# A change to a kernel

A Trainium2 kernel in raw Bass. Each change is traced through the code before it is run; then its result is given, and at the end why.

## The inputs

From the reference program:

~~~python
D_MODEL = 2048
BATCH = 1
SEQ = 256
DEPTH = 2
CHUNK = 64
N_MIXERS = 3
EPS = 1e-6
DA_HEAD_DIM = 128
DA_HEADS = D_MODEL // (2 * DA_HEAD_DIM)
DA_VALUE_DIM = 2 * DA_HEAD_DIM
Q_BLOCK = 128
S5_GROUP = 16
S5_GROUPS = D_MODEL // S5_GROUP
S5_STATE = 64
S5_DT_MIN = 0.001
S5_DT_MAX = 0.1
RET_QK_DIM = 256
RET_HEADS = D_MODEL // RET_QK_DIM
RET_V_DIM = 2 * RET_QK_DIM
ROPE_BASE = 10000.0
D_FF = 4 * D_MODEL
N_A = (DEPTH + N_MIXERS - 1) // N_MIXERS
N_B = (DEPTH + N_MIXERS - 2) // N_MIXERS
N_C = DEPTH // N_MIXERS
F32 = jnp.float32
DEPTH_2 = 1
FOX_HEAD_DIM = 128
FOX_WIDTH = D_MODEL // 2
FOX_HEADS = FOX_WIDTH // FOX_HEAD_DIM
RWKV_HEAD_DIM = 64
RWKV_WIDTH = D_MODEL // 2
RWKV_HEADS = RWKV_WIDTH // RWKV_HEAD_DIM
DECAY_LORA = max(32, int(round(D_MODEL ** 0.5 * 1.8 / 32)) * 32)
AAA_LORA = max(32, int(round(D_MODEL ** 0.5 * 1.8 / 32)) * 32)
RMS_EPS = 1e-6
GN_EPS = 64e-5
L2_EPS = 1e-12
FOX_COLS = sum(FOX_SIZES)
RWKV_COLS = sum(RWKV_SIZES)
def setup_inputs(seed=0):
    out = dict(first_inputs(seed))
    for name, value in second_inputs(seed + 1).items():
        if name != "x":
            out[name + "_2"] = value
    return out
def setup_inputs(seed=0):
    import zlib
    import numpy as np
    out = dict(_drawn_inputs(seed))
    spreads = {}
    factors = {'a_subln': 3.411,
     'b_a_re': 64.0,
     'b_a_im': 30.12,
     'b_log_dt': 36.576,
     'b_b_re': 41.192,
     'b_b_im': 44.288,
     'b_c_re': 42.984,
     'b_c_im': 45.912,
     'fox_forget_bias_2': 21.92,
     'rwkv_w2_2': 4.965,
     'rwkv_a0_2': 5.784,
     'rwkv_r_k_2': 3.746,
     'rwkv_ln_w_2': 4.389,
     'rwkv_ln_b_2': 8.0}
    for name, (base, spread) in spreads.items():
        noise = np.random.default_rng([zlib.crc32(name.encode()), seed]).standard_normal(out[name].shape)
        drawn = base * np.exp(spread * noise) if base else spread * noise
        out[name] = __import__('jax').numpy.asarray(drawn.astype(out[name].dtype))
    for name, factor in factors.items():
        out[name] = (out[name] * factor).astype(out[name].dtype)
    return out
~~~

## The kernel

This version passes the check below. Parts that the changes do not touch are left out, as marked.

~~~python
import math
from contextlib import ExitStack
import concourse.bass as bass
from concourse import mybir
F32 = mybir.dt.float32
F32R = mybir.dt.float32r
U16 = mybir.dt.uint16
ALU = mybir.AluOpType
ACT = mybir.ActivationFunctionType
AX = mybir.AxisListType.X
P = 128
S = 256
MT = S // P
D = 2048
KT = D // P
NW = 512
UK = 2
UNITS = KT // UK
HALF = UNITS // 2
SLOTS = (3, 6, 8)
DA_SLOTS = (2, 4, 6)
RAW = 4
SPLIT = 4
QT = D // NW
GROUPS = KT // 2
FB = 4
EPS = 1e-6
NEG = -1.0e30
DA_HEADS = 8
DA_HD = 128
DA_VD = 256
DA_ITEMS = DA_HEADS * MT
LAMBDA_INIT = 0.8 - 0.6 * math.exp(-0.3 * 0)
H1 = D // 2
F_HD = 128
F_HEADS = H1 // F_HD
F_ITEMS = F_HEADS * MT
F_SCALE = F_HD ** -0.5
R_HD = 64
R_HEADS = H1 // R_HD
R_PAIRS = R_HEADS // 2
LORA = 96
LC = F_HEADS + 2 * LORA
GN_EPS = 64e-5
L2_EPS = 1e-12
NEG_DECAY = -math.exp(-0.5)
TC = 64
LEVELS = 5
A_BANKS = [(2, 0, 6, 4), (0, 2, 6, 4)]
ENTERED = [(1,), (0, 1)]
MOVED = [1, 0]
S5_C = 16
S5_P = 64
S5_GROUPS = D // S5_C
S5_PAIRS = S5_GROUPS // 2
TWO_PI_A = 6.28125
TWO_PI_B = 8117.0 / 2 ** 22
TWO_PI_C = 2 * math.pi - TWO_PI_A - TWO_PI_B
ROUND = 1.5 * 2 ** 23
PI_BELOW = 3.1415925
S5_STEPS = 41
S5_PHASES = 35
S5_L = 4
GLU_FIRST = (0, 4, 1, 5, 2, 6, 3, 7)
S5_N = S // S5_L
S5_B = 16
S5_HP = S5_PAIRS // 2
S5_BASE = S5_STEPS + 6
S5_HIGH = 72 + 1
S5_TURNED = S5_HIGH + 54
S5_CHOSEN = S5_TURNED + 7
S5_CLEAR = S5_CHOSEN + 1
S5_POWERS = [S5_BASE + 25, S5_BASE + 53]
S5_KERNELS = [S5_BASE + 28, S5_BASE + 56]
# ... lines 75 to 81 stand in the diff
class Steps:
    def __init__(self, names):
        self.value = {name: i + 1 for i, name in enumerate(names)}
        assert len(self.value) == len(names)
        self.passed = 0
    def __getitem__(self, name):
        return self.value[name]
    def mark(self, sem, ins, *name):
        self.passed += 1
        assert self.value[name] == self.passed, (name, self.passed, self.value[name])
        ins.then_inc(sem, 1)
def da_groups():
    names = []
    for w in range(DA_HEADS // 2):
        if w:
            names += [("p", 4 * w - 4 + l) for l in range(4)]
        if w == DA_HEADS // 2 - 1:
            names += [("q", w, g) for g in range(2)] + [("k", w, g) for g in range(2)]
        if w:
            names += [("o", 2 * w - 2 + e) for e in range(2)]
    names += [("p", DA_ITEMS - 4 + l) for l in range(4)]
    names += [("o", DA_HEADS - 2 + e) for e in range(2)]
    return {name: n for n, name in enumerate(names)}
def da_steps():
    pe, act, dve = [], [], []
    for j in range(DA_HEADS // 2):
        for n in range(7):
            i = 4 * j + n
            sums, scores = [("sum", i - 3)] * (n >= 3), [("score", i)] * (n < 4)
            pe += scores + sums if j == DA_HEADS // 2 - 1 else sums + scores
            if n >= 3:
                act += [("out", i - 3), ("sq", i - 3)]
            if n < 4:
                act += [("exp", i, 0), ("exp", i, 1)]
            if 1 <= n <= 4:
                dve += [("rs", i - 1), ("c1", i - 1), ("e1", i - 1), ("prob", i - 1)]
            if n < 4:
                dve += ([("low", i)] if i % 2 else []) + [("mask", i), ("max", i), ("nmax", i)]
        act += [("std", j)]
        dve += [("rstd", j)] + [("norm", 4 * j + n) for n in range(4)]
    return pe, act, dve
def fox_steps():
    pe = [("shift", 0), ("cum",), ("lT",)]
    act = [("lo", 0), ("lo", 1), ("fe",), ("fl",), ("tanh",), ("lT",), ("nc",)]
    dve = [("bias", 0), ("bias", 1), ("abs",), ("min",), ("lmul", 0), ("ladd", 0), ("lmul", 1), ("ladd", 1), ("lf",), ("ncl",)]
    for n in range(F_ITEMS + 3):
        sums, turns, probs, scores = n >= 3, 2 <= n <= F_ITEMS + 1, 1 <= n <= F_ITEMS, n < F_ITEMS
        pe += [("fv", n - 3)] * sums + [("ft", n - 2)] * turns + [("fs", n)] * scores
        act += [("fv", n - 3)] * sums + [("ft", n - 2)] * turns + [("fe", n)] * scores
        dve += [("fr", n - 1), ("fp", n - 1)] * probs
        dve += ([("fc", n)] * (n % 2) + [("fm", n), ("fx", n), ("fn", n)]) * scores
    act += [("sz", 0), ("sz", 1)]
    for m in range(MT):
        dve += [("oz", m), ("og", m)]
    return pe, act, dve
def rwkv_steps():
    pe, act, dve = [], [], [("one",)]
    for m in range(MT):
        pe += [("lin", m), ("cum", m), ("tot", m)] + [("T", m, i) for i in range(8)]
        act += [("decay",)] * (m == 0) + [("sigw", m), ("sgH", m), ("siga", m)]
        act += [("sz", i) for i in range(MT)] * (m == 0) + [("sqrt", m)]
        act += [("E2", m), ("E1", m), ("E0", m), ("E3", m), ("lam", m)] + [("T", m, i) for i in range(8)]
        dve += [("kk0", m), ("kk2", m), ("kks", m), ("sgL", m), ("ka", m), ("k'", m)]
        dve += [("kkm", m), ("kkr", m), ("kk", m), ("b", m), ("sum", m, 0), ("sum", m, 1), ("bo0", m), ("bo1", m), ("bon", m)]
        dve += [("kkh", m), ("rh", m), ("bh", m), ("kh", m), ("bt", m), ("kt", m)]
        dve += [("zz", i) for i in range(MT)] * (m == 0)
    ends = [[(name, m) for name in ("mu", "nm", "yc", "y2", "vs", "sr", "yn", "yw", "ob")] for m in range(MT)]
    early = {2: ends[0][0:2], 3: ends[0][2:3], 4: ends[0][3:4], 5: ends[0][4:5]}
    for m in range(MT):
        pe += [("A", m, j) for j in range(4)] + [("L", m), ("AV", m)]
        act += [("AV", m, e) for e in range(2)]
        dve += [("A", m, j, e) for j in range(4) for e in range(2)]
        dve += [(name, m, k) for k in range(2) for name in ("gi", "x0", "xi")] + [("xt", m, k) for k in range(2)]
        for lv in range(1, LEVELS + 2):
            for k in range(2):
                pe += [("G", m, lv, k)] if lv <= LEVELS else []
                pe += [("H", m, lv, k)]
                dve += [("Q", m, lv, k, i) for i in range(2)] if lv <= LEVELS else []
                dve += early[lv] if m and k and lv in early else []
                dve += [("bv", 0)] * (m == 0 and (lv, k) == (2, 1)) + [("tb", 0)] * (m == 0 and (lv, k) == (4, 1))
# ... lines 162 to 190 left out
class Tally:
    def __init__(self):
# ... lines 193 to 203 left out
        self.missed = 0
        self.mlps = 0
def build(nc, I, out):
    with ExitStack() as ctx:
# ... lines 208 to 506 left out
        def _(sp):
# ... lines 508 to 529 left out
            def stream_mlp(w1, w2, lead, tail=None):
                c0, blocks = t.chunk, FB if t.mlps else FIRST
# ... lines 532 to 538 left out
                for b in range(FB):
# ... lines 540 to 546 left out
                    for v in range(4):
                        for p in range(UNITS):
                            if v < 2 and p == HALF and b < blocks:
                                turn_halves(b, v + 2)
                            if tail and b == FB - 1 and v == 3 and p in (3, 5):
# ... lines 552 to 555 left out
                t.chunk += 8 * FB
# ... lines 557 to 634 left out
            last = (t.chunk + 8 * FB - 4) * UNITS + SPLIT
# ... lines 636 to 678 left out
        def _(pool):
# ... lines 680 to 895 left out
            def halves_of_words():
                f0 = SECOND_FILL - 8 * FB
                for b in range(FB):
                    for c in range(4):
# ... lines 900 to 905 left out
                        pool.wait_ge(turned_in[c], 16 * (FIRST + b))
# ... lines 907 to 1002 left out
        def _(pe):
# ... lines 1004 to 1065 left out
            def mlp(after=None, tail=False):
# ... lines 1067 to 1070 left out
                def paired(b, after, by_pe):
                    c, fill = b * 8 + (c0 + 4), b * 8 + (f0 + 4)
                    for p, (h, j) in enumerate(PAIRED):
# ... lines 1074 to 1077 left out
                        if p == UNITS and after:
                            after(4)
# ... lines 1080 to 1095 left out
                    if after:
                        after(5)
                def block_of(b, first=None, after=None, by_pe=False):
                    for c in range(4):
                        product(b * 8 + (c0 + c), b * 8 + (f0 + c), c % 2, xH, xL, first=first if c == 0 else None,
                                mid=(lambda: turned(b, c - 1)) if by_pe and c else None)
                        if after:
                            after(c)
                    paired(b, after, by_pe)
                    for c in range(2, 4):
                        product(b * 8 + (c0 + 4 + c), b * 8 + (f0 + 4 + c), c % 2, hH, hL)
                        if after:
                            after(4 + c)
                block_of(0, lead_first, after)
                if after:
                    for b in range(1, FB):
                        block_of(b, after=lambda c: after(8 * b + c), by_pe=b >= FIRST)
                else:
                    with pe.Fori(1, FB - 1 if tail else FB) as b:
                        block_of(b)
                t.chunk += 8 * FB
                t.fill += 8 * FB
                t.group += 8 * FB
                if tail:
                    lead_begins()
                    block_of(FB - 1)
# ... lines 1122 to 1258 left out
            mlp(after=s5_turns)
# ... lines 1260 to 1721 left out
        def _(act):
# ... lines 1723 to 1775 left out
            def high(n, nh, bank, dst):
                act.wait_ge(group_done, n + 1 - t.missed)
# ... lines 1778 to 1797 left out
            def lead_begins():
                t.lead = t.group
                t.group += GROUPS
                t.missed += 2 * (QT - 1) if t.norm else 0
# ... lines 1802 to 1809 left out
                        high(t.lead + g, None, g % 2, xH[:, 2 * g:2 * g + 2])
            def lead_square(q, count=1):
                if q == QT - 1:
                    nc.scalar.activation(small[:, 103 + t.norm:104 + t.norm], eps, ACT.Sqrt)
                if q:
                    act.wait_ge(sumsq_done, MT * (QT * (t.norm - 1) + q))
                for m in range(MT):
                    nc.scalar.activation(wk[m][:].rearrange("p a s -> p (a s)"), X[:, m, q * NW:(q + 1) * NW], ACT.Square,
                                         accum_out=ssq[:, m, q:q + 1]).then_inc(sumsq_done, 1)
            def lead_root():
                act.wait_ge(ssum_done, t.norm)
                nc.scalar.activation(std, ss, ACT.Sqrt, bias=eps, scale=1.0 / D).then_inc(std_done, 1)
            def lead_ends(ready):
                split(t.chunk, 1, units=(4, 5))
                lead_high(3)
                split(t.chunk, 1, units=(6, 7))
                ready(3)
                lead_square(3)
                lead_root()
            def mlp(after=None, ready=added, tail=False):
                lead_ends(ready)
                c0, f0, q0, n0 = t.chunk, t.fill, t.square, t.mlps * FIRST
                g0 = t.group
                def block_of(b, after=None, entry=False, tail=False, by_pe=False):
                    def turned_by_pe(c):
                        for g in range(2):
                            high(b * 8 + (g0 + 2 * c + g), None, g, hH[:, 4 * c + 2 * g:4 * c + 2 * g + 2])
                    def turned(c):
                        act.wait_ge(turned_in[c], b * 16 + 16 * (n0 + 1))
                        for g in range(2):
                            two = slice(4 * c + 2 * g, 4 * c + 2 * g + 2)
                            nc.scalar.copy(hH[:, two], hT[:, two]).then_inc(group_high, 1)
                    def halves(c):
                        n = 4 * b + c
                        if n:
                            act.wait_ge(first_out[(n - 1) % 4], 16 * ((n - 1) // 4 + 1))
                        for m in range(MT):
                            act.wait_ge(acc_free, b * 16 + (2 * (f0 + c) + 5 + m))
                            nc.scalar.copy(halved_rows[:, m], halves_of(stg[:, 0, m])).then_inc(halved_first, 1)
                        act.wait_ge(halved_first, MT * (n + 1))
                        act.dma_start(by_token(plane_dram[c]), halved_rows).then_inc(first_out[c], 16)
                    for c in range(8):
                        if after and not by_pe and 1 <= c <= 4:
                            split(b * 8 + (c0 + c), 1, units=(4,))
                            halves(c - 1)
                            split(b * 8 + (c0 + c), 1, units=(5, 6, 7))
                        elif c or not entry:
                            split(b * 8 + (c0 + c), 1)
                        if by_pe and 1 <= c <= 4:
                            turned_by_pe(c - 1)
                        if tail and c >= 6:
                            for q in (0, 1) if c == 6 else (2,):
                                added(q)
                                lead_square(q)
                        last = after and b == FB - 1 and c == 7
                        split(b * 8 + (c0 + c + 1), 0, units=(0, 1, 2) if last else None)
                        if tail and c >= 6:
                            for q in (0, 1) if c == 6 else (2,):
                                lead_high(q)
                        if c < 4:
                            if not after and (c or not entry):
                                act.wait_ge(halved, b * (4 * MT) + MT * c)
                            done(b * 8 + (c0 + c))
                            for m in range(MT):
                                nc.scalar.activation(stg[:, 0, m], acc[c % 2][m][:], ACT.Relu).then_inc(relu_done, 1)
                        if not by_pe and 1 <= c <= 4:
                            turned(c - 1)
                        if after:
                            after(c)
                block_of(0, after, entry=True)
                if after:
                    for b in range(1, FB):
                        if b == FIRST:
                            t.missed += 8 * FIRST
                        block_of(b, after=lambda c: after(8 * b + c), by_pe=b >= FIRST)
                else:
                    with act.Fori(1, FB - 1 if tail else FB) as b:
                        block_of(b)
                t.chunk += 8 * FB
                t.fill += 8 * FB
                t.group += 8 * FB
                t.square += 8 * FB
                t.x_ready = 4 + 2 * t.fill
                t.missed += 0 if after else 8 * FB
                t.mlps += 1
                if tail:
                    lead_begins()
                    block_of(FB - 1, tail=True)
            act.dma_start(gain[0:1, 0:NW], I["norm_mix"][0:1, 0:NW]).then_inc(gain_first[0], 16)
            act.wait_ge(const_b, 3)
            act.dma_start(lamv[:], I["a_lambda"].rearrange("o a d -> o (a d)").broadcast_to([P, 4 * DA_HD])).then_inc(lam_in, 16)
            act.dma_start(subg[:], I["a_subln"].broadcast_to([P, DA_VD])).then_inc(lam_in, 16)
            lead_begins()
            lead_high(0)
            split(0, 0, units=(0,))
            for q in range(1, QT):
                split(0, 0, units=(q,))
                lead_high(q)
            g0 = t.group
            def first_root(i):
                if i < 2:
                    for q in (2 * i, 2 * i + 1):
                        act.wait_ge(x_in[q], 16)
                        lead_square(q)
                if i == 2:
                    lead_root()
                if i == 3:
                    act.wait_ge(lam_step, 4)
                    nc.scalar.activation(lame, lams, ACT.Exp).then_inc(lam_exp, 1)
            def qk_turned(w, kind):
                for g in range(2):
                    act.wait_ge(group_done, g0 + DG["qk"[kind], w, g] + 1)
                    dst = (qT, kT)[kind]
                    k = 4 * w + 2 * g
                    nc.scalar.copy(dst[:, k:k + 2], tp[g][:]).then_inc(group_free, 1)
            def qkv_out(c):
                done(c)
                w, kind = c // 3, c % 3
                if c == 0:
                    act.wait_ge(scale_done, 1)
                for m in range(MT):
                    dst = stg[:, c % 2, m]
                    if kind == 2:
                        dst = va[:, m, w * NW:(w + 1) * NW]
                    elif w and m == 0:
                        act.wait_ge(qk_halved, MT * (2 * (w - 1) + 2 - kind))
                    nc.scalar.activation(dst, acc[c % 2][m][:], ACT.Copy, scale=rstd[:, m:m + 1]).then_inc(acc_free, 1)
            def exps(i):
                nk = (i % 2 + 1) * P
                act.wait_ge(d_dve, DDVE["nmax", i])
                for b in range(2):
                    e = ms[:, i % 2, b, 0:nk]
                    DACT.mark(d_act, nc.scalar.activation(e, e, ACT.Exp, bias=anm[:, i % 2, b:b + 1], scale=DA_HD ** -0.5,
                                                          accum_out=asum[:, i % 2, b:b + 1]), "exp", i, b)
            def turned_probs(i):
                act.wait_ge(group_done, g0 + DG["p", i] + 1)
                if i >= 2:
                    act.wait_ge(d_pe, DPE["sum", i - 2])
                nk = (i % 2 + 1) * P
                nc.scalar.copy(pT[:, i % 2].rearrange("p k q -> p (k q)")[:, 0:nk], tp[i % 2][:, 0, 0:nk]).then_inc(group_free, 1)
            def outs(i):
                h, qt = i // 2, i % 2
                act.wait_ge(d_pe, DPE["sum", i])
                o = oa[:, qt, h * DA_VD:(h + 1) * DA_VD]
                DACT.mark(d_act, nc.scalar.copy(o, tp[i % 2][:, 1]), "out", i)
                act.wait_ge(d_act, DACT["out", i])
                DACT.mark(d_act, nc.scalar.activation(osq[:], o, ACT.Square, accum_out=oss[:, i:i + 1]), "sq", i)
            def head_norm(j):
                four = slice(4 * j, 4 * j + 4)
                act.wait_ge(d_act, DACT["sq", 4 * j + 3])
                DACT.mark(d_act, nc.scalar.activation(ostd[:, four], oss[:, four], ACT.Sqrt, bias=eps, scale=1.0 / DA_VD), "std", j)
            def head_high(j):
                for h in (2 * j, 2 * j + 1):
                    high(g0 + DG["o", h], None, h % 2, hH[:, 2 * h:2 * h + 2])
            def items(j, n):
                if 3 <= n < 7:
                    outs(4 * j + n - 3)
                if 2 <= n < 6:
                    turned_probs(4 * j + n - 2)
                if n < 4:
                    exps(4 * j + n)
                if n == 7:
                    head_norm(j)
            def slot(c, i):
                w, kind = c // 3, c % 3
                if c == 0:
                    first_root(i)
# ... lines 1977 to 2041 left out
            mlp(after=s5_scalars)
# ... lines 2043 to 2079 left out
            def gelus(b):
# ... lines 2081 to 2085 left out
                if j >= 2:
                    act.wait_ge(group_done, n0 + j - 1 - t.missed)
# ... lines 2088 to 2092 left out
            for k in range(S5_B + 5):
# ... lines 2094 to 2104 left out
                if k >= 6 and k % 2 == 0:
                    j = (k - 6) // 2
                    act.wait_ge(group_done, n0 + j + 1 - t.missed)
# ... lines 2108 to 2361 left out
        def _(dve):
# ... lines 2363 to 2483 left out
            def mlp(after=None, tail=None):
# ... lines 2485 to 2489 left out
                assert not tail or f0 == SECOND_FILL - 8 * FB
                def block_of(b, after=None, entry=False, tail=None, by_pe=False):
# ... lines 2492 to 2500 left out
                    for c in range(8):
# ... lines 2502 to 2508 left out
                        last = after and b == FB - 1 and c == 7
# ... lines 2510 to 2525 left out
                        if after:
                            after(c)
                block_of(0, after, entry=True)
                if after:
                    for b in range(1, FB):
                        block_of(b, after=lambda c: after(8 * b + c), by_pe=b >= FIRST)
                else:
                    with dve.Fori(1, FB - 1 if tail else FB) as b:
                        block_of(b)
                t.chunk += 8 * FB
                t.fill += 8 * FB
                t.high += 8 * FB
                t.group += 8 * FB
                t.square += 8 * FB
                if tail:
                    lead_begins()
                    block_of(FB - 1, tail=tail)
# ... lines 2543 to 2800 left out
            mlp(after=s5_vectors)
# ... lines 2802 to 3290 left out
~~~

## The check

Each version is built for the chip and then run in the instruction-level simulator with its race detector on. The run must end, and the outputs must be finite and agree with the reference within bounds. A version can fail by a data race, a semaphore race, a deadlock, NaN or inf, wrong values, a read of memory that it has not written, or a refusal by the build. The simulator fills memory that was never written with NaN and refuses most reads of bytes that still belong to an earlier tile.

## Change 1, to the kernel above

~~~diff
--- before.py
+++ after.py
@@ -75,7 +75,7 @@
 MASK_STEPS = 61 + 2
 SECOND_FILL = 12 + 4 + 8 * FB + 8 + 8 * FB
 LEADS = (1, 3, 4)
-FIRST = FB - 1
+FIRST = FB
 MISSED = 8 * FIRST + 8 * FB + 3 * 2 * (QT - 1)
 PAIRED = [(h, j) for h in range(2) for j in range(6)] + [(h, j) for h in range(2) for j in (6, 7)]
 SECOND = PAIRED + [(c, j) for c in (2, 3) for j in range(UNITS)]
~~~

### Trace

1. The diff has one hunk. `FIRST` goes from `FB - 1` = 3 to `FB` = 4. Every user follows:
   - `MISSED` goes from 8*3 + 32 + 18 = 74 to 8*4 + 32 + 18 = 82.
   - The SP queue's `blocks` in `stream_mlp` changes.
   - The Pool wait `16 * (FIRST + b)` and ACT's `n0 = t.mlps * FIRST` change.
   - So do `by_pe=b >= FIRST` on PE, ACT and DVE, and ACT's `if b == FIRST: t.missed += 8 * FIRST`.

   No tile shape in the printed lines changes. The semaphores touched include `turned_in`, `first_out`, `halved_first`, `group_done` and `group_free`.

2. Do all queues agree on which blocks of the first MLP are turned by DMA? SP uses `blocks = FB if t.mlps else FIRST`, so at `t.mlps` = 0 `b < blocks` now holds for b = 0..3. PE, ACT and DVE loop `for b in range(1, FB)` with `by_pe=b >= FIRST`, so b = 1, 2, 3 all give False. Block 3 is therefore a DMA block on all four queues, and the choice is consistent.

3. Does ACT's path for block 3 have its counts? `turned(c)` waits for `turned_in[c]` at `b * 16 + 16 * (n0 + 1)`, which is 64 at b = 3, n0 = 0; four SP turns of 16 each reach it. `halves(c)` has n = 12 + c and waits for `first_out[(n - 1) % 4]` at 16 * ((n - 1) // 4 + 1). For n = 12 that is `first_out[3]` >= 48, given by blocks 0, 1 and 2. At n = 15, `halved_first` is awaited at 32, matching 16 units of two copies. These close on their own arithmetic.

4. Do the second MLP's bases move too? ACT has n0 = 1 * 4, so block 0 waits `turned_in[c]` >= 80, the fifth turn. Pool waits `16 * (FIRST + b)`, 64 at b = 0. Each is one increment of 16 above its old value, and SP now issues one more turn per c in the first MLP. The bases agree.

5. Which groups does `group_done` count? `high` waits `group_done` >= `n + 1 - t.missed`. A by-PE block calls `turned_by_pe`, which uses `high(b * 8 + (g0 + 2 * c + g), ...)`: eight group numbers per block, each with a real `group_done`. A DMA block uses `turned_in` instead, yet `t.group += 8 * FB` advances over all 32 numbers. `t.missed` must therefore grow by eight per DMA block. The ordinary MLP confirms this with `t.missed += 0 if after else 8 * FB`.

6. First MLP before the change, run by hand: b = 1, 2 add nothing; at b = 3 `b == FIRST` holds and `t.missed += 24`. Block 3 then waits for real groups. At the end `t.group` is up 32 and `t.missed` up 24, with eight real groups. This balances.

7. The same loop after the change: b takes 1, 2, 3 while FIRST is 4, so `if b == FIRST` is never true. The end line adds 0 because `after` is set. `t.group` rises by 32, `t.missed` by 0, and no MLP group is turned by PE. Any later ACT `high` or `group_done` wait is 32 too high.

8. Is this value used afterwards? The printed lines after `mlp(after=s5_scalars)` include `act.wait_ge(group_done, n0 + j - 1 - t.missed)` and `n0 + j + 1 - t.missed`, and each later lead calls `high(t.lead + g, None, g % 2, ...)`. Suppose G real groups precede the next lead. ACT then asks for about G + 33 where PE will have signalled G + 1.

9. Can PE run 32 groups ahead to satisfy it? The groups land in `tp[g % 2]`, and ACT's copies out of them increment `group_high`, so reuse after two groups plausibly depends on ACT. PE's wait lines are left out. PE also needs the `xH` halves that ACT writes from those groups before its next products. ACT stands at its wait, PE lacks its operands, and neither moves. Even without a slot wait, the last ACT wait would exceed the groups ever produced.

10. Could another failure come first? `MISSED` is 82 while ACT's `t.missed` would finish at 50 by the printed additions. If an unseen assertion compares them, the build would refuse; no printed line does so. A race in block 3's DMA path is not visible, since its counts closed in steps 3 and 4.

11. Weighing: the missing 32 in `t.missed` is certain on every schedule and stops ACT soon after the first MLP. The forecast is a hang, with a build refusal through an unseen check as the lesser possibility.

Verdict before the run: it deadlocks (chance of passing: 4 in 100).

### Result

The version deadlocked.

~~~text
DeadlockException: Deadlock detected!
simulate(): machine quiescent with 9 timeline(s) still parked — deadlock:
  Core 0: ACT waits for PE, PE waits for ACT.
  The program has branches, so an instruction said to be still to come may never run.
  Core 0: ACT is stuck at I-21827 (TensorCopy, kernel.py:2108): group_done (Sem127) is 39 and must be >= 71. PE I-9828 (Matmult, kernel.py:1323) would add 1, but comes 55 instructions after I-9766, where PE is stuck; 26 more instructions would add to it.
  Core 0: PE is stuck at I-9766 (EventSemaphore, just before kernel.py:1286): s_act (Sem215) is 33 and must be >= 34. ACT I-21834 (Activation, kernel.py:2061) would add 1, but comes 5 instructions after I-21827, where ACT is stuck; 62 more instructions would add to it.
  Core 0: PL is stuck at I-3037 (TensorTensor, kernel.py:880): s_dve (Sem216) is 34 and must be >= 36. DVE I-26212 (TensorScalarPtr, kernel.py:2846) would add 1, but comes 2 instructions after I-26209, where DVE is stuck; 61 more instructions would add to it.
  Core 0: DVE is stuck at I-26209 (TensorTensor, kernel.py:2860): group_high (Sem128) is 56 and must be >= 57. ACT I-21827 (TensorCopy, kernel.py:2108) would add 1, but ACT is stuck at it; 63 more instructions would add to it.
  Core 0: SP is stuck at I-1103 (DMACopy, kernel.py:570): s_pe (Sem214) is 28 and must be >= 32. PE I-
~~~

## Trying a fix

Step 7 already found this fault. ACT's `n0 + j + 1 - t.missed` wants `group_done` >= 71 where 39 is there, exactly the missing 32. PE's wait for `s_act` 34, against 33, needs a later ACT instruction; the other parked queues follow.

~~~diff
--- before.py
+++ after.py
@@ -1891,5 +1891,5 @@
                 t.square += 8 * FB
                 t.x_ready = 4 + 2 * t.fill
-                t.missed += 0 if after else 8 * FB
+                t.missed += 8 * FB if FIRST == FB or not after else 0
                 t.mlps += 1
                 if tail:
~~~

After the first MLP `t.missed` now gains 32, so the stuck wait asks for 39, which PE has signalled. Adding it after the loop leaves the callbacks inside the blocks alone, and the final `t.missed` becomes 82, equal to `MISSED`. The risk is in left-out lines: a PE or DVE count of groups, or a buffer or ordering that block 3 now shares with later work, which the deadlock may have hidden. The arithmetic favours a pass. Chance of passing: 77 in 100.

The patched version passed the check.

The run confirms that the program now ends, and with right values, so block 3's DMA path, which the deadlock could have hidden, holds in the check; the patched version was not run on a chip. The patch cures the count and adds no wait. It gives up neither an overlap nor any part of the change, and the branch inside the loop still serves a `FIRST` from 1 to `FB - 1`.

## Why change 1 failed

The rule that decides the case comes from the code: a wait on `group_done` must ask for the number of groups that PE really signals, so each block turned by DMA has to enter `t.missed` before the next wait that subtracts it. Before the change `FIRST = FB - 1` kept `b == FIRST` inside `range(1, FB)`, and the branch ran. A chip would hang too, since semaphore waits order its engines (not run).

The trace in hindsight. The forecast was right. Steps 5 to 7 decided it, and they hold: the unreachable branch leaves `t.missed` 32 short. Step 8's "about G + 33" is exact with G = 38, and the wait met was its S5 one, not a later lead. Step 9 rested on left-out PE lines when it guessed at slot reuse and `xH`; the message shows PE parked on `s_act` instead. Step 10's doubt about an assertion is settled: the failing version was built and ran to the deadlock, and the patched version passed.

To carry over. When a split constant is moved outside the range that the loop covers, look for accounting inside the loop under `if b == FIRST:` that is now never reached, and recompute the first later wait that subtracts that count.
